# A change to a kernel

A Trainium2 kernel in raw Bass. Each change is traced through the code before it is run; then its result is given, and at the end why.

## The inputs

From the reference program:

~~~python
D_MODEL = 1024
BATCH = 1
SEQ = 512
DEPTH = 2
N_A_LAYERS = DEPTH // 2
N_B_LAYERS = DEPTH - N_A_LAYERS
SSM_EXPAND = 2
D_INNER = SSM_EXPAND * D_MODEL
SSM_HEAD_DIM = 64
SSM_HEADS = D_INNER // SSM_HEAD_DIM
SSM_GROUPS = 4
SSM_STATE = 128
CONV_WIDTH = 4
CHUNK = 256
CONV_DIM = D_INNER + 2 * SSM_GROUPS * SSM_STATE
SSM_IN_DIM = D_INNER + CONV_DIM + SSM_HEADS
MLA_HEADS = 16
QK_NOPE = 64
QK_ROPE = 32
V_HEAD = 64
Q_LORA = 384
KV_LORA = 256
ROPE_BASE = 10000.0
Q_BLOCK = 128
MLA_IN_DIM = Q_LORA + MLA_HEADS * V_HEAD
EPS = 1e-6
DEPTH_2 = 1
CHUNK_2 = 128
A_WIDTH = D_MODEL
A_HEADS = 8
A_HEAD_DIM = A_WIDTH // A_HEADS
B_WIDTH = D_MODEL
B_GROUPS = 16
B_GROUP_DIM = B_WIDTH // B_GROUPS
CONV_WIDTH_2 = 3
D_FF = ((8 * D_MODEL // 3 + 127) // 128) * 128
N_IN = 2 * A_WIDTH + 3 * B_WIDTH + 2 * D_MODEL
_drawn_inputs = setup_inputs
def setup_inputs(seed=0):
    out = dict(first_inputs(seed))
    for name, value in second_inputs(seed + 1).items():
        if name != "x":
            out[name + "_2"] = value
    return out
def setup_inputs(seed=0):
    import zlib
    import numpy as np
    out = dict(_drawn_inputs(seed))
    spreads = {}
    factors = {'g_pre': 3.906,
     'ssm_conv_b': 4.161,
     'ssm_g_out': 6.064,
     'kv_g_in': 8.0,
     'kv_g_latent': 8.0,
     'mla_g_q': 8.0,
     'g_final': 82.313,
     'sgu_norm_2': 100.375,
     'sgu_b_2': 92.041,
     'ffn2_norm_2': 20.116,
     'ssm_D': 2.926,
     'ffn1_norm_2': 8.0,
     'mix_norm_2': 3.879,
     'conv_w_2': 3.138,
     'w_proj_b_2': 3.172}
    for name, (base, spread) in spreads.items():
        noise = np.random.default_rng([zlib.crc32(name.encode()), seed]).standard_normal(out[name].shape)
        drawn = base * np.exp(spread * noise) if base else spread * noise
        out[name] = __import__('jax').numpy.asarray(drawn.astype(out[name].dtype))
    for name, factor in factors.items():
        out[name] = (out[name] * factor).astype(out[name].dtype)
    return out
~~~

## The kernel

This version passes the check below. Parts that the changes do not touch are left out, as marked.

~~~python
from collections import defaultdict
from contextlib import ExitStack
import numpy as np
import concourse.bass as bass
from concourse import mybir
F32 = mybir.dt.float32
F32R = mybir.dt.float32r
BF16 = mybir.dt.bfloat16
I32 = mybir.dt.int32
ACT = mybir.ActivationFunctionType
ALU = mybir.AluOpType
AX = mybir.AxisListType
D = 1024
S = 512
KT = D // 128
EPS = 1e-6
# ... lines 17 to 26 left out
MAGIC = 12582912.0
PI = float(np.float32(np.pi)) - 2e-7
# ... lines 29 to 35 stand in the diff
        ("kv_g_in", 8), ("kv_g_latent", 2), ("g_q", 3), ("g_final", 8), ("ffn1_norm", 8), ("mix_norm", 8),
        ("sgu_norm", 8), ("conv_w2", 24), ("ffn2_norm", 8), ("final_norm", 8), ("dt_bias", 1), ("A_log", 1),
# ... lines 38 to 93 left out
def ssm_steps():
    steps, due, gates, no = [], [], [], 0
    waiting, last = [], -1
    def tile(n, early=()):
# ... lines 98 to 100 left out
        side = list(early)
# ... lines 102 to 153 left out
    tile(1, [(1, ("mix", 0, 0)), (2, ("spread", 0)), (3, ("mix", 0, 1)), (5, ("mix", 0, 2)), (6, ("mix", 0, 3))])
# ... lines 155 to 159 left out
    tile(19, [(5, ("spread", 1)), (7, ("tok", 0))])
# ... lines 161 to 204 left out
    def up(self):
        self.n += 1
        return self.h
# ... lines 208 to 210 left out
        self.met = {}
    def wait_ge(self, sem, value):
        if self.met.get(sem.name, 0) < value:
            self.met[sem.name] = value
            self.engine.wait_ge(sem, value)
class Banks:
    def __init__(self):
        self.bank, self.full, self.empty, self.before, self.top = {}, {}, {}, {}, {}
    def place(self, key, bank, full, empty):
        self.bank[key], self.full[key], self.empty[key] = bank, full, empty
        self.before[key] = self.top.get(bank)
        self.top[bank] = key
# ... lines 223 to 229 left out
class Squares:
    def __init__(self):
        self.slot, self.square, self.folded, self.gone = {}, {}, {}, {}
        self.n, self.turn, self.last = 0, 0, [None, None]
    def add(self, key):
# ... lines 235 to 243 left out
        self.folded[key] = len(self.folded) + 1
# ... lines 245 to 247 left out
def build_in(nc, dr, out, top):
    def sem(name):
        return top.enter_context(nc.semaphore(name))
    def sb(name, shape, dt=F32, stack=top, side="right"):
        return stack.enter_context(nc.sbuf_tensor(name, shape, dt, side=side))
    def low(name, shape, dt, stack):
        return sb(name, shape, dt, stack, "left")
    wr = [low(f"wr{i}", [128, 1024], F32R, top) for i in range(NS)]
    wl = [low(f"wl{i}", [128, 1024], F32R, top) for i in range(NS)]
    XR = low("XR", [128, KT, S], F32R, top)
    XL = low("XL", [128, KT, S], F32R, top)
    raw = [sb(f"raw{i}", [128, 1024]) for i in range(NR)]
    H = sb("H", [128, KT, S])
    SQ = [sb(f"SQ{i}", [128, S]) for i in range(2)]
    ACC = sb("ACC", [128, S])
    TB = sb("TB", [128, S])
    RS = sb("RS", [128, S])
    cols, nv = vec_columns()
    vec = sb("vec", [128, nv])
    ident = sb("ident", [128, 128])
    ones = sb("ones", [128, 128])
    identb = sb("identb", [128, 128], BF16)
    mneg = sb("mneg", [128, 128], BF16)
# ... lines 271 to 276 stand in the diff
    SZ = [sb(f"SZ{i}", [128, S], F32, ph) for i in range(3)]
    DW = sb("DW", [128, KT, 32], F32, ph)
    ph2 = ExitStack()
    LL = [low(f"LL{i}", [128, 2, 1664], F32, ph2) for i in range(2)]
    BC = low("BC", [128, 2, S], F32, ph2)
    tri = low("tri", [128, S], F32, ph2)
    pick = low("pick", [128, 32], F32R, ph2)
    before = low("before", [128, 128], F32, ph2)
# ... lines 285 to 314 left out
    TQ = low("TQ", [128, S], F32, ph)
    RK = low("RK", [128, S], F32, ph)
    TA = low("TA", [128, S], F32, ph)
    TS = low("TS", [128, S], F32, ph)
    OT = low("OT", [128, S], F32, ph)
# ... lines 320 to 323 left out
    ph = ExitStack()
    HRS.append(low("ffn1HR", [128, FT, S], F32R, ph))
# ... lines 326 to 331 stand in the diff
    UG = low("UG", [128, 8, S], F32, ph2)
# ... lines 333 to 346 left out
    GAS.append([low(f"ffn2GA{i}", [128, S], F32, ph) for i in range(2)])
    UPS.append([low(f"ffn2UP{i}", [128, S], F32, ph) for i in range(2)])
    ph.close()
# ... lines 350 to 355 stand in the diff
    s_raw = [sem(f"s_raw{i}") for i in range(NR)]
# ... lines 357 to 359 left out
    s_hi, s_lo, s_unit = sem("s_hi"), sem("s_lo"), sem("s_unit")
# ... lines 361 to 366 stand in the diff
    a_step, v_step, g_step = Chain(sem("s_act_step")), Chain(sem("s_dve_step")), Chain(sem("s_pool_step"))
# ... lines 368 to 378 left out
    s_craw, s_kr, s_krope, s_ckhi, s_cklo = [sem("s_" + n) for n in ("craw", "kr", "krope", "ckhi", "cklo")]
    s_cqhi, s_cqlo = sem("s_cqhi"), sem("s_cqlo")
    s_rk, s_tq, s_sg, s_sgs, s_v, s_vt = sem("s_rk"), sem("s_tq"), sem("s_sg"), sem("s_sgs"), sem("s_v"), sem("s_vt")
# ... lines 382 to 385 left out
    s_hn, s_ga, s_gs, s_up, s_hg, s_hhi, s_hlo = [sem("s_" + n) for n in ("hn", "ga", "gs", "up", "hg", "hhi", "hlo")]
    s_vg, s_vsq, s_vgn, s_ug, s_ugg = [sem("s_" + n) for n in ("vg", "vsq", "vgn", "ug", "ugg")]
    s_mt, s_g1, s_gu, s_yahi, s_yalo = [sem("s_" + n) for n in ("mt", "g1", "gu", "yahi", "yalo")]
    s_c1, s_mid, s_cwx, s_ybhi, s_yblo = [sem("s_" + n) for n in ("c1", "mid", "cwx", "ybhi", "yblo")]
    s_e, s_es, s_proj, s_mg, s_mghi, s_mglo = [sem("s_" + n) for n in ("e", "es", "proj", "mg", "mghi", "mglo")]
# ... lines 391 to 395 left out
    unit = {name: i for i, name in enumerate(seq)}
    POOL_LO = range(unit["qa", 0], unit["qb", 3] + 1)
    DVE_HI = range(unit["qa", 0], unit["mla_out", 1] + 1)
# ... lines 399 to 414 stand in the diff
        return 8 * stage + t + 1
    sizes = {"g0": 4, "g1": 4, "g2": 4, "g3": 4, "kv": 8, "ck": 2, "cq": 3, "m1": 8, "m2": 8, "mx": 8, "f2": 8,
             "fin": 7}
    accs = {n: TB if n in ("g1", "g3", "m2") else ACC for n in ("x", *sizes)}
    sq = Squares()
# ... lines 420 to 428 left out
    bk = Banks()
# ... lines 430 to 470 left out
    bk.place("spread g3", 2, (s_spread, spreads["g3"] + 1), (s_ynorm, 16))
    ring = Ring([0, 1, 2, 4])
    for n in range(4):
# ... lines 474 to 493 stand in the diff
                     (s_vt, 4 * hf + i + 1))
# ... lines 495 to 500 left out
        for kind, g, i in pieces[h + 1]:
# ... lines 502 to 532 left out
    def place_ffn(f):
        ring = Ring([0, 1, 2, 4, 5, 6, 7] if f == 0 else [1, 2, 4, 5, 6, 7, 0])
        name = f"ffn{f + 1}"
        for j in range(2 * FT):
# ... lines 537 to 552 stand in the diff
            for p in range(2):
# ... lines 554 to 558 left out
                bk.place(("spread", p), b, (s_spread, spreads[f"fin{p}"] + 1), (s_fin, KT))
    place_ffn(0)
    for hf in range(2):
# ... lines 562 to 571 stand in the diff
            bk.place(("ug", j), ring.next(), whole("mix_in", j), (s_ug, j + 1))
# ... lines 573 to 625 left out
    def _(e):
# ... lines 627 to 643 left out
        def sums(key, at=0, bank=None):
            b = "sum " + (key if bank is None else bank)
            o = opened(b) if at == 0 else PB[bk.bank[b]]
            if key == "x":
                w.wait_ge(s_const, 3)
                w.wait_ge(s_xall, 1)
            else:
                w.wait_ge(s_fold, sq.folded[key, sizes[key] - 1])
            for i in range(4):
                m = e.matmul(o[:, at + i:at + i + 1], accs[key][:, 128 * i:128 * i + 128], ones[:, 0:1], start=True,
                             stop=True)
            m.then_inc(s_sums, 1)
        def spread(key):
            o = opened("spread " + key)
            w.wait_ge(*rooted[key])
            r4 = root_of.get(key, RN)
            for i in range(4):
                m = e.transpose(o[:, 128 * i:128 * i + 128], r4[:, i:i + 1].to_broadcast([128, 128]), ident[:, :])
            m.then_inc(s_spread, 1)
        def tile_of(key, name, n, xr, xl, k=KT, ready=None, side=None):
            o = opened(key)
            r, l = take(name, n)
            for t in range(k):
                if side is not None:
                    side(t)
                if ready is not None:
                    w.wait_ge(ready[0], ready[1] + t + 1)
                c = slice(128 * t, 128 * t + 128)
                m = three(o[:, :], r[:, c], l[:, c], xr[:, t, :], xl[:, t, :], t == 0, t == k - 1)
            m.then_inc(s_unit, 1)
# ... lines 674 to 741 left out
        def first_mixer():
# ... lines 743 to 745 left out
            for what, n, *more in steps:
                if what == "tile":
                    tile_of(("p", n), "ssm_in", n, XR, XL, ready=(s_xlo, 0) if n == 32 else None,
                            side=lambda t: [ssm_side(*x) for at, x in more[1] if at == t])
# ... lines 750 to 772 left out
        def latents():
            for k in range(4):
                r, l = take("kv_down", k)
                for t in (2 * k, 2 * k + 1):
# ... lines 777 to 800 stand in the diff
                    o = opened(("v", hf, i))
                    if i == 0:
                        r, l = take("ukv_v", hf)
# ... lines 804 to 877 left out
        def attention():
# ... lines 879 to 895 left out
            for n in range(3, 8):
                o = opened(("mo", n))
                r, l = take("mla_out", n)
                for t in range(KT):
                    w.wait_ge(s_xlo, tile_x(3, t))
                    c = slice(128 * t, 128 * t + 128)
                    m = three(o[:, :], r[:, c], l[:, c], XR[:, t, :], XL[:, t, :], t == 0, t == KT - 1)
                    if n == 7 and t < KT - 1:
                        m.then_inc(s_mlo, 1)
# ... lines 905 to 925 stand in the diff
                    r, l = take(name + "_out", 3 * c + n)
# ... lines 927 to 932 left out
        def early_sums(p):
            o = opened(("sum", p))
            w.wait_ge(s_fold, sq.folded["fin", 6])
# ... lines 936 to 978 left out
        def second_mixer():
            for hf in range(2):
                for k in range(4):
# ... lines 982 to 991 stand in the diff
                            tk = slice(128 * i, 128 * i + 128)
                            e.matmul(o[:, :], XR[:, t, tk], r[:, c], start=t == 0, stop=False)
                            e.matmul(o[:, :], XR[:, t, tk], l[:, c], start=False, stop=False)
# ... lines 995 to 1021 left out
                tile_of(("mx", n), "mix_out", n, MG[:, 0], MG[:, 1], ready=(s_mglo, 0))
# ... lines 1023 to 1030 left out
    def _(e):
# ... lines 1032 to 1044 left out
        def square(key, src, gain=1.0):
# ... lines 1046 to 1057 left out
        def gate(what, n):
            if what == "cgate":
                i = conv_no[n]
                dst = YN[:, n - 16, :] if n < 32 else BC[:, (n - 32) // 4, :]
# ... lines 1062 to 1070 left out
        def side(what, *m):
            if what == "prior":
                w.wait_ge(s_cm, 1)
                e.activation(HQ[:, :], CM[:, :], ACT.Copy).then_inc(s_hq, 1)
                w.wait_ge(s_hq, 1)
                for q in range(4):
                    o = e.activation(CH[0:32, 128 * q:128 * q + 128], HQ[32 * q:32 * q + 32, :].bitcast(F32), ACT.Copy)
                o.then_inc(s_chh, 1)
            elif what == "flip":
                w.wait_ge(*bk.full["flip"])
                e.activation(CMT[:, :, :].rearrange("p a b -> p (a b)"), PB[3][:, 128:256], ACT.Copy).then_inc(c.up(), 1)
                w.wait_ge(c.h, c.n)
                e.activation(NCT[:, :, :].rearrange("p a b -> p (a b)"), CMT[:, :, :].rearrange("p a b -> p (a b)"),
                             ACT.Copy, scale=-1.0)
                e.activation(DTT[:, :, :].rearrange("p a b -> p (a b)"), PB[3][:, 0:128], ACT.Copy).then_inc(s_nct, 1)
# ... lines 1086 to 1167 left out
        def latents():
# ... lines 1169 to 1179 left out
            for i, n in enumerate(MLA_ORDER):
                hi()
                if i == 0:
                    for t in range(2):
                        w.wait_ge(s_craw, t + 1)
                        w.wait_ge(s_rot, 1)
                        e.activation(CK[:, 0, t, :], craw[t], ACT.Copy, scale=col("kv_g_latent", t)).then_inc(s_ckhi, 1)
                        square(("ck", t), craw[t])
# ... lines 1188 to 1194 stand in the diff
                    e.activation(SG[:, n - 3, :], SG[:, n - 3, :], ACT.Silu).then_inc(s_sgs, 1)
            for hf in range(2):
# ... lines 1197 to 1203 stand in the diff
            b = bk.bank["pt", h, piece - 1]
# ... lines 1205 to 1274 left out
        def second_mixer():
            for hf in range(2):
                for k in range(4 + hf):
                    hi()
# ... lines 1279 to 1285 stand in the diff
                    e.activation(SQ[i % 2][:, :], part, ACT.Square, accum_out=vs[:, i, hf:hf + 1]).then_inc(s_vsq, 1)
# ... lines 1287 to 1351 left out
    def _(e):
# ... lines 1353 to 1371 left out
        def fold(*key):
            w.wait_ge(s_sq, sq.square[key])
            acc = accs[key[0]]
            if key[1] > 1:
                w.wait_ge(s_fold, sq.folded[key[0], key[1] - 1])
            i = sq.slot[key]
            e.tensor_tensor(acc[:, :], acc[:, :], SQ[i][:, :], ALU.add).then_inc(s_fold, 1)
        def x_lo(st, t, src, gain):
            w.wait_ge(s_xhi, tile_x(st, t))
            r = XR[:, t, :].bitcast(F32)
            if gain is None:
                e.tensor_tensor(XL[:, t, :], src, r, ALU.subtract).then_inc(s_xlo, 1)
            else:
                e.scalar_tensor_tensor(out=XL[:, t, :], in0=src, scalar=gain, in1=r, op0=ALU.mult,
# ... lines 1386 to 1391 stand in the diff
            for i in range(3):
                w.wait_ge(c.h, c.n)
                e.scalar_tensor_tensor(out=SS[:, k], in0=dst[:, k], scalar=1.0, in1=dst[:, k], op0=ALU.mult,
                                       op1=ALU.mult).then_inc(c.up(), 1)
                w.wait_ge(c.h, c.n)
                e.scalar_tensor_tensor(out=SS[:, k], in0=SS[:, k], scalar=-0.5, in1=SV[:, k], op0=ALU.mult,
                                       op1=ALU.mult).then_inc(c.up(), 1)
                w.wait_ge(c.h, c.n)
                m = e.scalar_tensor_tensor(out=dst[:, k], in0=SS[:, k], scalar=1.5, in1=dst[:, k], op0=ALU.add,
                                           op1=ALU.mult)
                m.then_inc(done if i == 2 and done is not None else c.up(), 1)
        def root(key, n=D):
            w.wait_ge(*bk.full["sum " + key])
            e.tensor_scalar(SV[:, :], PB[3][:, 0:4], 1.0 / n, EPS, ALU.mult, ALU.add).then_inc(s_sv, 1)
            w.wait_ge(s_sv, taken[key])
            newton(RN, s_root)
        def row_scale(key):
            b = bk.bank["spread " + key]
            w.wait_ge(*bk.full["spread " + key])
            e.tensor_copy(RS[:, :], PB[b][:, :]).then_inc(s_rs, 1)
        def sum_of(key, n):
            w.wait_ge(*bk.full["sum " + key])
            if key != "g0":
                w.wait_ge(s_groot, rooted[key][1] - 1)
            e.tensor_scalar(GV[:, :], PB[bk.bank["sum " + key]][:, 0:4], 1.0 / n, EPS, ALU.mult, ALU.add).then_inc(s_sv, 1)
# ... lines 1417 to 1464 left out
        def side(what, *m):
            if what == "xsum":
                root("x")
            elif what == "xscale":
                row_scale("x")
            elif what == "prior":
                w.wait_ge(*bk.full["prior"])
                e.tensor_copy(prior[:, :], PB[3][:, 0:1]).then_inc(s_pv, 1)
                w.wait_ge(s_pv, 1)
                e.tensor_scalar(CM[:, :], CM[:, :], prior[:, 0:1], None, ALU.add).then_inc(s_cm, 1)
                evict(16)
                w.wait_ge(s_hq, 1)
                e.tensor_tensor(T1[:, :], CM[:, :], HQ[:, :].bitcast(F32), ALU.subtract).then_inc(c.up(), 1)
                w.wait_ge(c.h, c.n)
                for q in range(4):
                    o = e.tensor_copy(CH[32:64, 128 * q:128 * q + 128], T1[32 * q:32 * q + 32, :])
                o.then_inc(s_chl, 1)
            elif what == "mix":
                g, k = m
                n = S - 128 * k
                w.wait_ge(*bk.full["mix", g, k])
                e.tensor_tensor(CB[g % 2][:, OFF[k]:OFF[k] + n], PB[bk.bank["mix", g, k]][:, 0:n], tri[:, 0:n],
                                ALU.mult).then_inc(s_cb, 1)
            elif what == "tok":
                t = m[0]
                j, h = t % 4, 2 * t
                w.wait_ge(*bk.full["tok", t])
                w.wait_ge(s_nct, 1)
                if t >= 4:
                    w.wait_ge(s_y, t - 3)
                e.tensor_tensor(XD[:, :, j, :].rearrange("p s (a d) -> p s a d", a=2),
                                PB[bk.bank["tok", t]][:, :].rearrange("p (s a d) -> p s a d", s=4, a=2),
                                DTT[:, :, h:h + 2].unsqueeze(3).to_broadcast([128, 4, 2, 64]), ALU.mult).then_inc(s_xd, 1)
            elif what == "gfold":
                fold(f"g{m[0]}", 3)
            elif what == "gsum":
                sum_of(f"g{m[0]}", 512)
            elif what == "gscale":
                key = f"spread g{m[0]}"
                w.wait_ge(*bk.full[key])
                for t in range(4 * m[0], 4 * m[0] + 4):
                    e.scalar_tensor_tensor(out=YN[:, t, :], in0=YN[:, t, :], scalar=col("g_out", t),
                                           in1=PB[bk.bank[key]][:, :], op0=ALU.mult, op1=ALU.mult).then_inc(s_ynorm, 1)
# ... lines 1508 to 1528 left out
        def residual(stage, n, key, half=False):
# ... lines 1530 to 1640 left out
        def latents():
            for k in range(4):
# ... lines 1643 to 1645 left out
                if k == 0:
# ... lines 1647 to 1663 stand in the diff
                        w.wait_ge(s_ckhi, t + 1)
                        e.scalar_tensor_tensor(out=CK[:, 1, t, :], in0=craw[t], scalar=col("kv_g_latent", t),
                                               in1=CK[:, 0, t, :].bitcast(F32), op0=ALU.mult,
                                               op1=ALU.subtract).then_inc(s_cklo, 1)
                if i == 1:
# ... lines 1669 to 1672 left out
                    e.tensor_copy(TA[96:128, :], TB[64:96, :]).then_inc(c.up(), 1)
                if i == 2:
                    w.wait_ge(c.h, c.n)
                    e.tensor_tensor(TS[64:128, :], TA[64:128, :], RS[64:128, :], ALU.mult).then_inc(c.up(), 1)
# ... lines 1677 to 1680 left out
                    e.tensor_tensor(OT[96:128, :], PB[2][96:128, :], TS[96:128, :], ALU.mult).then_inc(s_kr, 1)
                if i == 3:
                    w.wait_ge(s_kr, 1)
                    e.tensor_tensor(KH[0][64:96, :], KH[0][64:96, :], OT[64:96, :], ALU.add)
                    e.tensor_tensor(KH[0][96:128, :], KH[0][96:128, :], OT[96:128, :], ALU.subtract).then_inc(c.up(), 1)
                    w.wait_ge(c.h, c.n)
# ... lines 1687 to 1704 stand in the diff
                    e.tensor_tensor(craw[2 + n], o[:, :], RS[:, :], ALU.mult).then_inc(s_craw, 1)
# ... lines 1706 to 1709 left out
                    if n:
                        fold("cq", n)
                else:
# ... lines 1713 to 1718 stand in the diff
                    if i < 2:
# ... lines 1720 to 1722 left out
                    w.wait_ge(*bk.full["q", g, i])
                    w.wait_ge(s_tq, 1)
# ... lines 1725 to 1729 left out
                    e.tensor_tensor(qt[96:128, :], o[64:96, :], TA[64:96, :], ALU.mult).then_inc(s_qt, 1)
# ... lines 1731 to 1733 left out
                    else:
                        e.tensor_tensor(last[64:96, :], o[96:128, :], TA[96:128, :], ALU.mult)
                        e.tensor_tensor(last[96:128, :], o[96:128, :], TQ[96:128, :], ALU.mult).then_inc(s_qt, 1)
# ... lines 1737 to 1743 stand in the diff
                            w.wait_ge(s_sc, 4 * (h - 4) + 4)
                        e.tensor_tensor(KH[h % 4][0:64, :], o[64 * p:64 * p + 64, :], RK[64 * p:64 * p + 64, :],
                                        ALU.mult).then_inc(s_kh, 1)
        def attention():
            project(-1)
            for h in range(18):
                if h < 16:
# ... lines 1751 to 1753 left out
                    for i, b, at, full in ((3, 2, 0, 1), (2, 3, 0, 3), (0, 3, 384, 3), (1, 4, 0, 4)):
                        n = 128 * (i + 1)
                        w.wait_ge(s_sc, 4 * h + full)
# ... lines 1757 to 1797 left out
        def ffn_side(f, j):
            if f == 0 and j == 0:
# ... lines 1800 to 1831 stand in the diff
                lo()
                ffn_side(f, j)
                for i in ffn_turn(f, j):
                    up, t = i % 2, i // 2
# ... lines 1836 to 1842 stand in the diff
                    e.tensor_tensor(hu, o[:, :], RS[:, :], ALU.mult).then_inc(s_up, 1)
# ... lines 1844 to 1848 left out
            for n in range(KT):
                for _ in range(3):
                    lo()
                w.wait_ge(s_hn, 8)
# ... lines 1853 to 1855 left out
        def second_mixer():
            for hf in range(2):
                for k in range(4):
# ... lines 1859 to 1868 stand in the diff
            w.wait_ge(c.h, c.n)
            e.tensor_scalar(SV[:, :], vr[:, :], 1.0 / D, EPS, ALU.mult, ALU.add).then_inc(c.up(), 1)
# ... lines 1871 to 1876 left out
            for j in range(10):
                if 1 <= j < 8:
                    lo()
                if j >= 2:
                    k = j - 2
                    o = PB[bk.bank["mt", k]]
                    g1 = G1[k % 3]
                    w.wait_ge(*bk.full["mt", k])
                    w.wait_ge(s_bias, 16)
                    e.scalar_tensor_tensor(out=g1[:, :].rearrange("p (c q) -> p c q", c=4),
                                           in0=o[:, :].rearrange("p (c q) -> p c q", c=4), scalar=col("sgu_norm", k),
                                           in1=BB[:, 128 * k:128 * k + 128].unsqueeze(1).to_broadcast([128, 4, 128]),
                                           op0=ALU.mult, op1=ALU.add).then_inc(s_g1, 1)
                    w.wait_ge(s_g1, k + 1)
                    w.wait_ge(s_ugg, k + 1)
                    e.tensor_tensor(g1[:, :], g1[:, :], UG[:, k, :], ALU.mult).then_inc(s_gu, 1)
                    w.wait_ge(s_yahi, k + 1)
# ... lines 1894 to 1900 stand in the diff
                m = e.memset(TP[i][:, S + 1:S + 2], 0.0)
            m.then_inc(c.up(), 1)
            w.wait_ge(c.h, c.n)
            for j in range(8):
# ... lines 1905 to 1907 left out
                w.wait_ge(*bk.full["c1", j])
                e.tensor_tensor(C1[:, :], PB[bk.bank["c1", j]][:, :], RS[:, :], ALU.mult).then_inc(s_c1, 1)
                lo()
                w.wait_ge(s_c1, j + 1)
                w.wait_ge(*bk.full["mid", j])
                e.tensor_tensor(mid, PB[bk.bank["mid", j]][:, :], C1[:, :], ALU.mult).then_inc(s_mid, 1)
                w.wait_ge(s_mid, j + 1)
                e.tensor_tensor(mid, mid, RS[:, :], ALU.mult).then_inc(c.up(), 1)
                w.wait_ge(c.h, c.n)
                e.tensor_scalar(cw, TP[i][:, 0:S], col("conv_w2", 3 * j), None, ALU.mult).then_inc(c.up(), 1)
# ... lines 1918 to 1929 left out
            for j in range(8):
                for p in range(2):
# ... lines 1932 to 1934 left out
                    w.wait_ge(*bk.full["e", j, p])
                    e.tensor_tensor(x, PB[bk.bank["e", j, p]][:, :], RS[:, :], ALU.mult).then_inc(s_e, 1)
                    lo()
                    w.wait_ge(*bk.full["proj", j, p])
# ... lines 1939 to 1942 left out
                e.tensor_tensor(m, m, TP[j % 2][:, 0:S], ALU.add).then_inc(s_mg, 1)
                w.wait_ge(s_mghi, j + 1)
                e.tensor_tensor(MG[:, 1, j, :], m, MG[:, 0, j, :].bitcast(F32), ALU.subtract).then_inc(s_mglo, 1)
            for n in range(8):
                lo()
# ... lines 1948 to 1953 stand in the diff
        for t in range(KT):
            x_lo(0, t, H[:, t, :], col("g_pre0", t))
# ... lines 1956 to 1962 left out
        for t in range(1, KT):
# ... lines 1964 to 1966 left out
            e.tensor_tensor(ACC[:, :], ACC[:, :], xsq[t], ALU.add).then_inc(s_xall if t == KT - 1 else c.up(), 1)
# ... lines 1968 to 1987 left out
            e.tensor_scalar(RT[:, k], PB[bk.bank["sum", p]][:, 4 + 2 * p:6 + 2 * p], 1.0 / D, EPS, ALU.mult,
                            ALU.add).then_inc(c.up(), 1)
# ... lines 1990 to 1993 left out
            e.scalar_tensor_tensor(out=SV[:, k], in0=PB[bk.bank["sum", p]][:, k], scalar=1.0 / D, in1=RT[:, k],
                                   op0=ALU.mult, op1=ALU.add).then_inc(s_sv, 1)
# ... lines 1996 to 2021 left out
    def _(e):
# ... lines 2023 to 2055 left out
        def spread_decay(h):
# ... lines 2057 to 2060 left out
            if h >= 6:
                w.wait_ge(s_ll, h - 1)
# ... lines 2063 to 2069 stand in the diff
            if key in ("g1", "g2", "g3"):
                w.wait_ge(s_spread, spreads[key])
            e.tensor_scalar(dst[:, :].bitcast(I32), GV[:, :].bitcast(I32), -0.5, float(0x5F3759DF), ALU.mult,
                            ALU.add).then_inc(c.up(), 1)
            for i in range(3):
                w.wait_ge(c.h, c.n)
                e.tensor_tensor(GW[:, :], dst[:, :], dst[:, :], ALU.mult).then_inc(c.up(), 1)
                mul(GW, GW, GV)
                w.wait_ge(c.h, c.n)
# ... lines 2079 to 2089 stand in the diff
            e.tensor_tensor(H[:, n, 256:512], H[:, n, 256:512], RS[:, 256:512], ALU.mult).then_inc(s_poolfin, 1)
def lhs_tiles(w, cols):
# ... lines 2092 to 2111 left out
    f["mla_in"] = lhs_tiles(z["mla_w_in"][0], np.arange(1408))
    up = z["kv_w_up"].reshape(256, 16, 128)
# ... lines 2114 to 2181 left out
~~~

## The check

Each version is built for the chip and then run in the instruction-level simulator with its race detector on. The run must end, and the outputs must be finite and agree with the reference within bounds. A version can fail by a data race, a semaphore race, a deadlock, NaN or inf, wrong values, a read of memory that it has not written, or a refusal by the build. The simulator fills memory that was never written with NaN and refuses most reads of bytes that still belong to an earlier tile.

## Change 1, to the kernel above

~~~diff
--- before.py
+++ after.py
@@ -29,7 +29,7 @@
 OFF = [0, 512, 896, 1152]
 POFF = [0, 128, 384, 768]
 TOFF = [0, 512, 1024, 896]
-READY = [3, 1]
+READY = [3, 3]
 POOL_OUT = [0, 1]
 MLA_ORDER = [3, 4, 5, 6, 0, 1, 2, 7, 8, 9, 10]
 VECS = [("g_pre0", 8), ("g_pre1", 8), ("conv_w", 96), ("conv_b", 24), ("ssm_D", 16), ("g_out", 16),
@@ -271,6 +271,9 @@
     SV, SS, RN, RQ, RT, RP, GV, GW, GN = [sb(n, [128, 4]) for n in ("SV", "SS", "RN", "RQ", "RT", "RP", "GV", "GW",
                                                                      "GN")]
     gain2 = sb("gain2", [128, KT])
+    QP, QV, QS, QW = [sb(n, [128, 16]) for n in ("QP", "QV", "QS", "QW")]
+    QA, QB = [sb(n, [128, 32]) for n in ("QA", "QB")]
+    QT32 = [sb(f"QT32{i}", [128, 32]) for i in range(2)]
     PB = [top.enter_context(nc.psum_tensor(f"pb{i}", [128, S], F32)) for i in range(8)]
     ph = ExitStack()
     YN = sb("YN", [128, 16, S], F32, ph)
@@ -326,6 +329,7 @@
     HLS.append(low("ffn1HL", [128, FT, S], F32R, ph))
     GAS.append([low(f"ffn1GA{i}", [128, S], F32, ph) for i in range(2)])
     UPS.append([low(f"ffn1UP{i}", [128, S], F32, ph) for i in range(2)])
+    RX = low("RX", [128, S], F32, ph)
     ph.close()
     YA = low("YA", [128, 2, 8, S], F32R, ph)
     VG = low("VG", [128, 4, 1024], F32, ph2)
@@ -350,6 +354,12 @@
     xsq = [ACC[:, :], SQ[0][:, :], SQ[1][:, :], CV[0][:, :], CV[1][:, :], TB[:, :], CB[0][:, 0:512], CB[0][:, 512:1024]]
     X, Kk, C = [SZ[1][:, 128 * i:128 * i + 128] for i in range(3)]
     cum = nc.dram_tensor("cum", (1, 4, 32, 128), F32, kind="Internal").ap()
+    row_no = {n: i for i, n in enumerate(("kv", "ck", "cq", "first", "both", "mx", "f2"))}
+    rows = nc.dram_tensor("rows", (len(row_no), 16, 32), F32, kind="Internal").ap()
+    def row_of(key):
+        return rows[row_no[key]:row_no[key] + 1].rearrange("a b c -> a (b c)").to_broadcast([128, S])
+    def columns_of(key):
+        return rows[row_no[key]].rearrange("(c q) j -> (q j) c", q=4)
     def col(name, i=0):
         at = cols[name][0] + i
         return vec[:, at:at + 1]
@@ -361,6 +371,7 @@
     s_xhi, s_xlo = sem("s_xhi"), sem("s_xlo")
     s_res = sem("s_res")
     s_sq, s_fold, s_sums, s_sv = sem("s_sq"), sem("s_fold"), sem("s_sums"), sem("s_sv")
+    s_red, s_row4, s_rowout, s_rows, s_cols = [sem("s_" + n) for n in ("red", "row4", "rowout", "rows", "cols")]
     s_groot, s_root, s_spread, s_rs, s_vroot = [sem("s_" + n) for n in ("groot", "root", "spread", "rs", "vroot")]
     s_const, s_warm = sem("s_const"), sem("s_warm")
     s_xsq, s_xall = sem("s_xsq"), sem("s_xall")
@@ -399,16 +410,14 @@
     steps, last_gates, tail = ssm_steps()
     convs = [x[1] for x in steps if x[0] == "conv"]
     conv_no = {n: i for i, n in enumerate(convs)}
-    spreads = {n: i for i, n in enumerate(("x", "g0", "g1", "g2", "g3", "kv", "ck", "cq", "both", "first", "mix", "f2",
-                                           "fin0", "fin1"))}
-    sums_no = {n: i + 1 for i, n in enumerate(("x", "g0", "g1", "g2", "g3", "kv", "ck", "cq", "m1", "m2", "mx", "f2",
-                                               "fin0", "fin1"))}
-    rooted = {n: (s_root, i + 1) for i, n in enumerate(("x", "kv", "first", "both", "mx", "f2", "fin0", "fin1"))}
-    rooted.update({n: (s_groot, i + 1) for i, n in enumerate(("g0", "g1", "g2", "g3", "ck", "cq"))})
-    rooted["mix"] = rooted["mx"]
-    root_of = {"both": RQ, "ck": RT, **{n: GN for n in ("g0", "g1", "g2", "g3", "cq")}}
-    taken = {n: i + 1 for i, n in enumerate(("x", "g0", "g1", "g2", "g3", "kv", "ck", "cq", "m", "m2", "mx", "f2", "fin0",
-                                            "fin1"))}
+    spreads = {n: i for i, n in enumerate(("x", "g0", "g1", "g2", "g3", "fin0", "fin1"))}
+    sums_no = {n: i + 1 for i, n in enumerate(("x", "g0", "g1", "g2", "g3", "fin0", "fin1"))}
+    rooted = {n: (s_root, i + 1) for i, n in enumerate(("x", "fin0", "fin1"))}
+    rooted.update({n: (s_groot, i + 1) for i, n in enumerate(("g0", "g1", "g2", "g3"))})
+    root_of = {n: GN for n in ("g0", "g1", "g2", "g3")}
+    taken = {n: i + 1 for i, n in enumerate(("x", "g0", "g1", "g2", "g3", "fin0", "fin1"))}
+    reduced = {n: (s_red, i + 1) for i, n in enumerate(("kv", "ck", "cq", "m1", "m2", "mx", "f2"))}
+    row_at = {n: (s_rows, 16 * i + 16) for i, n in enumerate(("kv", "ck", "cq", "both", "first", "mx", "f2"))}
     def whole(name, n):
         return s_unit, unit[name, n] + 1
     def tile_x(stage, t):
@@ -474,20 +483,9 @@
         bk.place(("ob", n), ring.next(), whole("ssm_out_b", 2 * n + 1), (s_res, 5 + n))
     for n in range(3):
         bk.place(("kd", n), n, whole("kv_down", 3), (s_craw, n + 1) if n < 2 else (s_kr, 1))
-    bk.place("sum kv", 3, (s_sums, sums_no["kv"]), (s_sv, taken["kv"]))
     ring = Ring([4, 5, 6, 0, 1])
     for i, n in enumerate(MLA_ORDER):
         bk.place(("mi", n), ring.next(), whole("mla_in", n), (s_craw, 3 + n) if n < 3 else (s_sg, n - 2))
-        if i == 0:
-            bk.place("spread kv", 3, (s_spread, spreads["kv"] + 1), (s_rs, 2))
-        if i == 2:
-            bk.place("sum ck", 7, (s_sums, sums_no["ck"]), (s_sv, taken["ck"]))
-        if i == 5:
-            bk.place("spread ck", 7, (s_spread, spreads["ck"] + 1), (s_rk, 1))
-        if i == 8:
-            bk.place("sum cq", 3, (s_sums, sums_no["cq"]), (s_sv, taken["cq"]))
-        if i == 10:
-            bk.place("spread cq", 3, (s_spread, spreads["cq"] + 1), (s_tq, 1))
     for hf in range(2):
         for i in range(4):
             bk.place(("v", hf, i), ring.next(), (s_v, 3 * hf + i + 1) if i < 3 else whole("ukv_v", hf),
@@ -537,16 +535,6 @@
             up, t = j % 2, j // 2
             bk.place((name, up, t), ring.next(), whole(name + "_in", FT * up + t),
                      (s_up if up else s_ga, FT * f + t + 1))
-            if f == 0 and j == 1:
-                bk.place("sum m", 3, (s_sums, sums_no["m2"]), (s_sv, taken["m2"]))
-            if f == 0 and j == READY[0]:
-                bk.place("spread both", 3, (s_spread, spreads["both"] + 1), (s_rs, 3))
-            if f == 0 and j == READY[0] + 2:
-                bk.place("spread first", 3, (s_spread, spreads["first"] + 1), (s_hn, 8))
-            if f == 1 and j == 0:
-                bk.place("sum f2", 3, (s_sums, sums_no["f2"]), (s_sv, taken["f2"]))
-            if f == 1 and j == READY[1]:
-                bk.place("spread f2", 3, (s_spread, spreads["f2"] + 1), (s_rs, 5))
         for c in range(KT if f == 0 else KT - 1):
             bk.place((name, 2, c), ring.next(), whole(name + "_out", 3 * c + 2), (s_res, 16 * (f + 1) + c + 1))
         if f == 1:
@@ -562,10 +550,6 @@
         for i in range(4):
             bk.place(("vg", hf, i), ((4, 5, 6, 7), (0, 1, 2, 4))[hf][i], whole("mix_v", 4 * hf + 3),
                      (s_vg, 4 * hf + i + 1))
-        if hf == 0:
-            bk.place("sum mx", 3, (s_sums, sums_no["mx"]), (s_sv, taken["mx"]))
-        else:
-            bk.place("spread mix", 3, (s_spread, spreads["mix"] + 1), (s_rs, 4))
     ring, mring = Ring([5, 6, 7]), Ring([0, 1, 2, 4])
     for j in range(10):
         if j < 8:
@@ -777,24 +761,11 @@
                     w.wait_ge(s_xlo, tile_x(1, t))
                     for n in range(3):
                         o = opened(("kd", n)) if t == 0 else PB[n]
-                        if t == 7 and n == 2:
-                            sums("kv")
                         c = slice(384 * (t % 2) + 128 * n, 384 * (t % 2) + 128 * n + 128)
                         m = three(o[:, :], r[:, c], l[:, c], XR[:, t, :], XL[:, t, :], t == 0, t == 7)
                 m.then_inc(s_unit, 1)
-            def side(i):
-                if i == 0:
-                    spread("kv")
-                if i == 2:
-                    sums("ck")
-                if i == 5:
-                    spread("ck")
-                if i == 8:
-                    sums("cq")
-                if i == 10:
-                    spread("cq")
-            for i, n in enumerate(MLA_ORDER):
-                tile_of(("mi", n), "mla_in", n, XR, XL, ready=(s_xlo, 16), side=lambda t: side(i) if t == 7 else None)
+            for n in MLA_ORDER:
+                tile_of(("mi", n), "mla_in", n, XR, XL, ready=(s_xlo, 16))
             w.wait_ge(s_cklo, 2)
             for hf in range(2):
                 for i in range(4):
@@ -905,21 +876,9 @@
                 m.then_inc(s_unit, 1)
         def ffn(f):
             name = f"ffn{f + 1}"
-            def side(j):
-                if f == 0 and j == 1:
-                    sums("m1", 0, "m")
-                    sums("m2", 4, "m")
-                if f == 0 and j == READY[0]:
-                    spread("both")
-                if f == 0 and j == READY[0] + 2:
-                    spread("first")
-                if f == 1 and j == 0:
-                    sums("f2")
-                if f == 1 and j == READY[1]:
-                    spread("f2")
             for j in range(2 * FT):
                 tile_of((name, j % 2, j // 2), name + "_in", FT * (j % 2) + j // 2, XR, XL,
-                        ready=(s_xlo, 32 if f == 0 else 48), side=lambda t: side(j) if t == 7 else None)
+                        ready=(s_xlo, 32 if f == 0 else 48))
             for c in range(KT if f == 0 else KT - 1):
                 o = opened((name, 2, c))
                 for n in range(3):
@@ -982,10 +941,6 @@
                     r, l = take("mix_v", 4 * hf + k)
                     for t in (2 * k, 2 * k + 1):
                         c = slice(512 * (t % 2), 512 * (t % 2) + 512)
-                        if t == 6 and hf == 0:
-                            sums("mx")
-                        if t == 6 and hf == 1:
-                            spread("mix")
                         w.wait_ge(s_xlo, tile_x(5, t))
                         for i in range(4):
                             o = opened(("vg", hf, i)) if t == 0 else PB[bk.bank["vg", hf, i]]
@@ -1188,7 +1143,7 @@
                 if n < 3:
                     w.wait_ge(s_craw, 3 + n)
                     e.activation(CQ[:, 0, n, :], craw[2 + n], ACT.Copy, scale=col("g_q", n)).then_inc(s_cqhi, 1)
-                    w.wait_ge(s_sums, sums_no["ck"])
+                    w.wait_ge(*reduced["ck"])
                     square(("cq", n), craw[2 + n])
                 else:
                     w.wait_ge(s_sg, n - 2)
@@ -1197,7 +1152,7 @@
                 hi()
                 for i in range(4):
                     w.wait_ge(*bk.full["v", hf, i])
-                    w.wait_ge(s_groot, 5)
+                    w.wait_ge(s_cols, 16)
                     e.activation(VT[:, i, 512 * hf:512 * hf + 512], PB[bk.bank["v", hf, i]][:, :], ACT.Copy,
                                  scale=RT[:, i:i + 1]).then_inc(s_vt, 1)
         def turned(h, piece, c0, c1):
@@ -1279,7 +1234,7 @@
                 for i in range(4):
                     part = VG[:, i, 512 * hf:512 * hf + 512]
                     w.wait_ge(*bk.full["vg", hf, i])
-                    w.wait_ge(*rooted["mx"])
+                    w.wait_ge(s_cols, 32)
                     e.activation(part, PB[bk.bank["vg", hf, i]][:, :], ACT.Gelu_apprx_tanh,
                                  scale=RN[:, i:i + 1]).then_inc(s_vg, 1)
                     w.wait_ge(s_vg, 4 * hf + i + 1)
@@ -1386,6 +1341,45 @@
                                        op1=ALU.subtract).then_inc(s_xlo, 1)
         def then(sem_, last):
             return sem_ if last else c.up()
+        def mean_row(key, n, scratch):
+            w.wait_ge(s_fold, sq.folded[key, sizes[key] - 1])
+            e.transpose(scratch[:, :], accs[key][:, :]).then_inc(c.up(), 1)
+            w.wait_ge(c.h, c.n)
+            e.tensor_reduce(QP[:, :], scratch[:, :].rearrange("p (b j) -> p b j", j=32), AX.X, ALU.add).then_inc(c.up(), 1)
+            w.wait_ge(c.h, c.n)
+            for q in range(4):
+                m = e.tensor_copy(scratch[0:32, 16 * q:16 * q + 16], QP[32 * q:32 * q + 32, :])
+            m.then_inc(c.up(), 1)
+            w.wait_ge(c.h, c.n)
+            e.tensor_reduce(QV[0:32, :], scratch[0:32, 0:64].rearrange("p (q b) -> p b q", q=4), AX.X,
+                            ALU.add).then_inc(s_red, 1)
+            w.wait_ge(*reduced[key])
+            if n is not None:
+                e.tensor_scalar(QV[0:32, :], QV[0:32, :], 1.0 / n, EPS, ALU.mult, ALU.add).then_inc(c.up(), 1)
+                w.wait_ge(c.h, c.n)
+        def row_root(dst):
+            e.tensor_scalar(dst[0:32, 0:16].bitcast(I32), QV[0:32, :].bitcast(I32), -0.5, float(0x5F3759DF), ALU.mult,
+                            ALU.add).then_inc(c.up(), 1)
+            for i in range(3):
+                w.wait_ge(c.h, c.n)
+                e.scalar_tensor_tensor(out=QS[0:32, :], in0=dst[0:32, 0:16], scalar=1.0, in1=dst[0:32, 0:16],
+                                       op0=ALU.mult, op1=ALU.mult).then_inc(c.up(), 1)
+                w.wait_ge(c.h, c.n)
+                e.scalar_tensor_tensor(out=QS[0:32, :], in0=QS[0:32, :], scalar=-0.5, in1=QV[0:32, :], op0=ALU.mult,
+                                       op1=ALU.mult).then_inc(c.up(), 1)
+                w.wait_ge(c.h, c.n)
+                e.scalar_tensor_tensor(out=dst[0:32, 0:16], in0=QS[0:32, :], scalar=1.5, in1=dst[0:32, 0:16],
+                                       op0=ALU.add, op1=ALU.mult).then_inc(c.up(), 1)
+            w.wait_ge(c.h, c.n)
+        def send_row(key, src):
+            k = row_no[key]
+            if k >= 2:
+                w.wait_ge(s_rowout, 16 * (k - 1))
+            e.transpose(QT32[k % 2][0:32, :], src[0:32, :]).then_inc(s_row4, 1)
+        def row_norm(key, n):
+            mean_row(key, n, SQ[0])
+            row_root(QA)
+            send_row(key, QA)
         def newton(dst, done, k=slice(0, 4)):
             e.tensor_scalar(dst[:, k].bitcast(I32), SV[:, k].bitcast(I32), -0.5, float(0x5F3759DF), ALU.mult,
                             ALU.add).then_inc(c.up(), 1)
@@ -1647,17 +1641,16 @@
                     after_residual(7, "kv", 1, "kv_g_in")
                 if k == 1:
                     fold("kv", 7)
+                    row_norm("kv", D)
                 if k == 3:
                     for i in range(6):
                         x_lo(2, i, H[:, i, :], col("g_pre1", i))
-                    root("kv")
             for t in range(6, KT):
                 x_lo(2, t, H[:, t, :], col("g_pre1", t))
             for i, n in enumerate(MLA_ORDER):
                 lo()
                 if i == 0:
-                    row_scale("kv")
-                    w.wait_ge(s_rs, 2)
+                    w.wait_ge(*row_at["kv"])
                     w.wait_ge(*whole("kv_down", 3))
                     for t in range(2):
                         e.tensor_tensor(craw[t], PB[t][:, :], RS[:, :], ALU.mult).then_inc(s_craw, 1)
@@ -1687,18 +1680,9 @@
                     for k in range(1, 4):
                         e.tensor_copy(KH[k][64:128, :], KH[0][64:128, :]).then_inc(s_krope, 1)
                 if i == 2:
-                    sum_of("ck", 256)
-                if i == 5:
-                    w.wait_ge(*bk.full["spread ck"])
-                    e.tensor_copy(RK[:, :], PB[7][:, :]).then_inc(s_rk, 1)
-                if i == 8:
-                    sum_of("cq", 384)
-                if i == 10:
-                    w.wait_ge(*bk.full["spread cq"])
-                    w.wait_ge(s_krope, 3)
-                    e.tensor_tensor(TQ[:, :], PB[3][:, :], TB[:, :], ALU.mult)
-                    e.tensor_tensor(TA[64:128, :], PB[3][64:128, :], TA[64:128, :], ALU.mult)
-                    e.tensor_copy(TS[96:128, :], PB[3][96:128, :]).then_inc(s_tq, 1)
+                    row_norm("ck", 256)
+                if i == 7:
+                    row_norm("cq", 384)
                 o = PB[bk.bank["mi", n]]
                 w.wait_ge(*bk.full["mi", n])
                 if n < 3:
@@ -1713,6 +1697,11 @@
                     e.tensor_tensor(SG[:, n - 3, :], o[:, :], RS[:, :], ALU.mult).then_inc(s_sg, 1)
             for hf in range(2):
                 lo()
+            w.wait_ge(*row_at["cq"])
+            w.wait_ge(s_krope, 3)
+            e.tensor_tensor(TQ[:, :], OT[:, :], TB[:, :], ALU.mult)
+            e.tensor_tensor(TA[64:128, :], OT[64:128, :], TA[64:128, :], ALU.mult)
+            e.tensor_copy(TS[96:128, :], OT[96:128, :]).then_inc(s_tq, 1)
         def project(h):
             for kind, g, i in pieces[h + 1]:
                 if kind == "q":
@@ -1737,7 +1726,7 @@
                 else:
                     o = PB[bk.bank["k", g, i]]
                     w.wait_ge(*bk.full["k", g, i])
-                    w.wait_ge(s_rk, 1)
+                    w.wait_ge(*row_at["ck"])
                     for p in range(2):
                         h = 4 * g + 2 * i + p
                         if h >= 4:
@@ -1800,32 +1789,28 @@
                 fold("m1", 7)
                 fold("m2", 7)
             if f == 0 and j == 1:
-                w.wait_ge(s_sums, sums_no["m2"])
-                e.tensor_scalar(SV[:, :], PB[3][:, 0:4], 1.0 / D, EPS, ALU.mult, ALU.add).then_inc(s_sv, 1)
-                w.wait_ge(s_sv, taken["m"])
-                newton(RN, s_root)
-                w.wait_ge(*rooted["first"])
-                e.tensor_tensor(RP[:, :], RN[:, :], RN[:, :], ALU.mult).then_inc(c.up(), 1)
-                w.wait_ge(c.h, c.n)
-                e.tensor_tensor(RP[:, :], RP[:, :], PB[3][:, 4:8], ALU.mult).then_inc(s_sv, 1)
-                w.wait_ge(s_sv, taken["m2"])
-                e.tensor_scalar(SV[:, :], RP[:, :], 1.0 / D, EPS, ALU.mult, ALU.add).then_inc(c.up(), 1)
-                w.wait_ge(c.h, c.n)
-                newton(RQ, None)
-                w.wait_ge(c.h, c.n)
-                e.tensor_tensor(RQ[:, :], RQ[:, :], RN[:, :], ALU.mult).then_inc(s_root, 1)
-            if f == 0 and j == READY[0]:
-                row_scale("both")
+                mean_row("m1", D, SQ[0])
+                row_root(QA)
+                send_row("first", QA)
+                e.tensor_tensor(QW[0:32, :], QA[0:32, 0:16], QA[0:32, 0:16], ALU.mult).then_inc(c.up(), 1)
+                w.wait_ge(c.h, c.n)
+                mean_row("m2", None, SQ[1])
+                e.tensor_tensor(QV[0:32, :], QV[0:32, :], QW[0:32, :], ALU.mult).then_inc(c.up(), 1)
+                w.wait_ge(c.h, c.n)
+                e.tensor_scalar(QV[0:32, :], QV[0:32, :], 1.0 / D, EPS, ALU.mult, ALU.add).then_inc(c.up(), 1)
+                w.wait_ge(c.h, c.n)
+                row_root(QB)
+                e.tensor_tensor(QB[0:32, 0:16], QB[0:32, 0:16], QA[0:32, 0:16], ALU.mult).then_inc(c.up(), 1)
+                w.wait_ge(c.h, c.n)
+                send_row("both", QB)
             if f == 0 and READY[0] + 2 <= j < READY[0] + 6:
-                w.wait_ge(*bk.full["spread first"])
+                w.wait_ge(*row_at["first"])
                 for n in (2 * (j - READY[0] - 2), 2 * (j - READY[0] - 2) + 1):
-                    e.scalar_tensor_tensor(out=H[:, n, :], in0=H[:, n, :], scalar=col("g_final", n), in1=PB[3][:, :],
+                    e.scalar_tensor_tensor(out=H[:, n, :], in0=H[:, n, :], scalar=col("g_final", n), in1=RX[:, :],
                                            op0=ALU.mult, op1=ALU.mult).then_inc(s_hn, 1)
             if f == 1 and j == 0:
                 fold("f2", 7)
-                root("f2")
-            if f == 1 and j == READY[1]:
-                row_scale("f2")
+                row_norm("f2", D)
         def ffn(f, gain):
             name = f"ffn{f + 1}"
             for j in range(2 * FT):
@@ -1836,7 +1821,7 @@
                     ga, hu = GAS[f][t % 2][:, :], UPS[f][t % 2][:, :]
                     o = PB[bk.bank[name, up, t]]
                     w.wait_ge(*bk.full[name, up, t])
-                    w.wait_ge(s_rs, 3 if f == 0 else 5)
+                    w.wait_ge(*row_at["both" if f == 0 else "f2"])
                     if not up:
                         e.tensor_tensor(ga, o[:, :], RS[:, :], ALU.mult).then_inc(s_ga, 1)
                         continue
@@ -1859,10 +1844,8 @@
                     lo()
                     if k == 0 and hf == 0:
                         fold("mx", 7)
-                    if k == 3 and hf == 0:
-                        root("mx")
-                    if k == 3 and hf == 1:
-                        row_scale("mix")
+                    if k == 1 and hf == 0:
+                        row_norm("mx", D)
             lo()
             w.wait_ge(s_vsq, 8)
             e.tensor_tensor(vr[:, :], vs[:, :, 0], vs[:, :, 1], ALU.add).then_inc(c.up(), 1)
@@ -1894,7 +1877,7 @@
                     e.tensor_tensor(YA[:, 1, k, :], g1[:, :], YA[:, 0, k, :].bitcast(F32), ALU.subtract).then_inc(s_yalo, 1)
                 if j < 8:
                     w.wait_ge(*bk.full["ug", j])
-                    w.wait_ge(s_rs, 4)
+                    w.wait_ge(*row_at["mx"])
                     e.tensor_tensor(UG[:, j, :], PB[bk.bank["ug", j]][:, :], RS[:, :], ALU.mult).then_inc(s_ug, 1)
             for i in range(2):
                 e.memset(TP[i][:, 0:1], 0.0)
@@ -1948,6 +1931,8 @@
                 residual(3, n, ("mx", n))
                 after_residual(n, "f2", 6, "ffn2_norm")
         e.memset(RQ[:, :], 0.0).then_inc(s_warm, 1)
+        for q in (QA, QB):
+            e.memset(q[:, :], 0.0).then_inc(c.up(), 1)
         for i in range(2):
             e.memset(U[i][:, 0:3], 0.0).then_inc(c.up(), 1)
         w.wait_ge(s_vec, 16)
@@ -2063,7 +2048,7 @@
             e.dma_start(DB[h % 2][:, :].rearrange("p (a b) -> p a b", a=4),
                         cum[:, :, h, :].to_broadcast([128, 4, 128])).then_inc(s_db[h % 2], 16)
         ahead = {"g0": range(4, 16), "g1": range(16, 28), "g2": range(28, 32)}
-        for key, dst in (("g0", GN), ("g1", GN), ("g2", GN), ("g3", GN), ("ck", RT), ("cq", GN)):
+        for key, dst in (("g0", GN), ("g1", GN), ("g2", GN), ("g3", GN)):
             for h in ahead.get(key, ()):
                 spread_decay(h)
             w.wait_ge(s_sv, taken[key])
@@ -2079,11 +2064,38 @@
                 e.tensor_scalar(GW[:, :], GW[:, :], -0.5, 1.5, ALU.mult, ALU.add).then_inc(c.up(), 1)
                 w.wait_ge(c.h, c.n)
                 e.tensor_tensor(dst[:, :], dst[:, :], GW[:, :], ALU.mult).then_inc(s_groot if i == 2 else c.up(), 1)
+        def row_out(key):
+            k = row_no[key]
+            w.wait_ge(s_row4, k + 1)
+            e.dma_start(rows[k], QT32[k % 2][0:16, :]).then_inc(s_rowout, 16)
+        def row_in(key, dst):
+            w.wait_ge(s_rowout, 16 * row_no[key] + 16)
+            e.dma_start(dst[:, :], row_of(key)).then_inc(s_rows, 16)
+        def cols_in(key, dst):
+            with nc.allow_non_contiguous_dma(reason="a column of four from a row"):
+                e.dma_start(dst[:, :], columns_of(key)).then_inc(s_cols, 16)
+        row_out("kv")
+        row_in("kv", RS)
+        row_out("ck")
+        row_in("ck", RK)
+        cols_in("ck", RT)
+        row_out("cq")
+        row_in("cq", OT)
         for j in POOL_LO:
             w.wait_ge(s_lo, j)
             w.wait_ge(s_hi, j + 1)
             e.tensor_tensor(wl[j % NS][:, 0:width(j)], raw[j % NR][:, 0:width(j)],
                             wr[j % NS][:, 0:width(j)].bitcast(F32), ALU.subtract).then_inc(s_lo, 1)
+        row_out("first")
+        row_out("both")
+        row_in("both", RS)
+        row_in("first", RX)
+        row_out("mx")
+        w.wait_ge(s_rowout, 16 * row_no["mx"] + 16)
+        cols_in("mx", RN)
+        row_in("mx", RS)
+        row_out("f2")
+        row_in("f2", RS)
         w.wait_ge(s_prescale, len(POOL_OUT))
         w.wait_ge(s_lastrow, 1)
         for i, n in enumerate(POOL_OUT):
~~~

### Trace

1. Hunks in order.
 - READY[1] becomes 3. New tiles QP, QV, QS, QW [128,16], QA, QB and QT32[0..1] [128,32]; RX [128,512] joins the ffn1 stack.
 - A DRAM tensor `rows` (7,16,32), `row_of`, `columns_of`; semaphores s_red, s_row4, s_rowout, s_rows, s_cols.
 - The tables for spreads, sums and roots shrink; `reduced` and `row_at` are new.
 - Bank 3 and bank 7 placements for sums and spreads go, and the tensor-engine `side` calls with them.
 - ACT waits move to `reduced["ck"]` and s_cols 16 and 32.
 - DVE gains `mean_row`, `row_root`, `send_row`, `row_norm`, and reads RS, RK, OT, RX behind s_rows.
 - Pool drops the ck and cq roots and gains `row_out`, `row_in`, `cols_in`.

2. Does the reduction give the right token order? `e.transpose(scratch, accs)` works in 32×32 blocks, as the Trainium skill's Vector page says, so scratch[32a+j, 32b+i] = acc[32a+i, 32b+j]. The first reduce gives QP[32a+j, b]. The four copies place quadrant q at columns 16q, and the second reduce gives QV[j,b], the sum for token 32b+j. After transposing QA, QT32[b,j] fills rows[k] as [b][j], linear index 32b+j. `columns_of` takes b = 4c+q to partition 32q+j, column c: token 128c+32q+j. Both forms agree with RS and RT.

3. Is any byte read unwritten? `send_row` transposes all 32 columns of QA or QB; columns 16..31 come from the added memsets, and columns 0..15 from `row_root`. Only partitions 0..31 are read. RX, RK, OT and RT are filled by DMA before a waiting read. This closes.

4. Is SQ[0] as scratch raced by ACT? For kv, the next squares are ck, which need s_craw, and DVE gives that after `row_norm("kv")`. For ck, the cq squares wait on `w.wait_ge(*reduced["ck"])`; s_red rises on the last reduce, which is the last reader of scratch. For mx, ACT writes SQ only after s_cols 32, which follows the row. m1 and m2 use SQ[0] and SQ[1] with their squares already folded. This holds.

5. Are QT32 slots reused safely? k=2 waits s_rowout 16, k=3 waits 32, k=4 waits 48, k=5 waits 64, k=6 waits 80. Slot k%2 was last read by DMA k-2, whose total is 16(k-1). At k=4, Pool had waited 48 in `row_in("cq")` before it issued the "first" DMA, so no later increment helps reach 48. The values match.

6. Can Pool block the rest? The order is kv, ck, cq, then the POOL_LO loop, then first and both. The cq row needs DVE at i == 7 of the mla_in tiles, whose low parts DVE makes itself with `lo()`. The `v` tiles follow with DVE `lo()`, then `w.wait_ge(*row_at["cq"])`. ACT's wait on s_cols 16 follows the ck row. After the qb units, the low parts of the mla_out units are made by DVE, and its residuals lead to "first". No cycle shows.

7. Is RS overwritten under a reader? kv: DVE's earlier RS reads precede `send_row`, and Pool waits on s_row4 and s_rowout. both: the last SG multiplications precede ffn1 on DVE. mx and f2: the prior RS reads precede the respective `row_norm` on DVE. Closed on the printed readers.

8. Does s_rowout admit confusion with first and both in flight? `row_out("first")` waits s_row4 4 and issues; `row_out("both")` waits s_row4 5 and issues with no completion wait between. `row_in("both", RS)` waits 16*4+16 = 80, the whole sum of five DMAs, so nothing can fill in for a missing part. `row_in("first", RX)` needs 64, already covered by 80. Safe here.

9. The same question for s_rows. Issue order is kv (16), ck (32), cq (48), both (64), first (80), mx (96), f2 (112), matching `row_at`.
 - kv: DVE waits 16 before it produces the ck row, so ck cannot be in flight then.
 - ck and cq can overlap, yet DVE first waits 48, the full sum; the later `row_at["ck"]` wait of 32 is skipped through `met`.
 - both and first: the lines are `row_in("both", RS)` and `row_in("first", RX)`, adjacent. After the first is issued, the only wait in the second is s_rowout >= 64, and Pool has already waited for 80. So both DMAs are in flight with s_rows at 48, each adding 16.

10. Who waits on the intermediate value? In ffn, f = 0: `w.wait_ge(*row_at["both" if f == 0 else "f2"])` is s_rows >= 64, followed by `e.tensor_tensor(ga, o[:, :], RS[:, :], ALU.mult)`. Let ten engines finish "both" and six finish "first": 48+10+6 = 64, and the wait passes with part of RS still holding the mla row. The Trainium skill's DMA page describes exactly this: a DMA's sixteen engines finish independently, and two DMAs in flight on one semaphore let the later one's early completions fill the count; it also gives no write ordering from using one queue. Could anything delay "first" until DVE has passed 64? No Pool wait on a DVE event stands between the two lines, and `row_at["first"]` (80) is reached by DVE only later, at j = 5. The suspicion does not close.

11. The remaining places. s_cols: ck's 16 is consumed by ACT in the `v` loop long before mx's DMA, which depends on later work. mx's `cols_in` and `row_in` use different semaphores. RX has a single 2048-byte fill, guarded by 80, the full sum. RN for mx is written by DMA after the mx row landed, guarded for ACT by s_cols 32.

12. Weighing: arithmetic, scratch reuse and slot reuse hold, and no cycle appears. The fault is the wait for 64 on s_rows, which increments of either of two unordered DMAs can meet on every run's issue order. The accompanying RS read is a possible data race or stale value, but the semaphore fault is the root. The forecast is a semaphore race; the remaining doubt is whether the checker treats DMAs on one Pool queue as ordered.

Verdict before the run: it fails with a semaphore race (chance of passing: 22 in 100).

### Result

The version failed with a semaphore race.

~~~text
SemaphoreRace: DVE (I-13937) waits for semaphore $131 s_rows >= 64, which can be met by Pool (I-15856) (incremented it to 64) and also by Pool (I-15857) (incremented it to 80): on hardware the wait may pass after either.
~~~

## Trying a fix

Step 10 found it: Pool's I-15856 is likely "both" (s_rows to 64), I-15857 "first" (to 80), and DVE's I-13937 the ffn wait. Pool must wait for 64 between them. The same slip on s_rowout, against `send_row("mx")` waiting for 64, needs its own wait.

~~~diff
--- before.py
+++ after.py
@@ -2088,6 +2088,8 @@
                             wr[j % NS][:, 0:width(j)].bitcast(F32), ALU.subtract).then_inc(s_lo, 1)
         row_out("first")
+        w.wait_ge(s_rowout, 16 * row_no["first"] + 16)
         row_out("both")
         row_in("both", RS)
+        w.wait_ge(*row_at["both"])
         row_in("first", RX)
         row_out("mx")
~~~

Pool issues "first" into RX only after s_rows has its four counted DMAs, so its increment comes after all that DVE's 64 counts. The s_rowout wait orders "both" after "first" likewise. Neither wait needs a later DVE event, so no cycle is expected, and no tile or count changes. The doubt is a fault hidden by the first: an overwrite of RS or RX against a left-out reader, or wrong values. A pass is the likelier outcome. Chance of passing: 77 in 100.

The patched version passed the check.

The pass confirms the two waits together; neither was tested alone, and nothing ran on a chip. The `s_rows` wait cures the fault and gives up the overlap of the two loads. That `s_rowout` "needs its own wait" is false: `row_in("both", RS)` already holds Pool to 80, and DVE awaits that row before `send_row("mx")`, so all five stores have landed before that wait begins. That wait only adds order, between the stores of "first" and "both".

## Why change 1 failed

The rule that decides: a DMA's increment that a wait does not count must come after the wait, or after those it counts, unless the full sum has already been waited for. Step 10 gives the reason from the Trainium skill's DMA page. The message's 64 and 80 are the totals of "both" and "first" in `row_at`, and neither order holds between them. Before the change DVE filled RS itself in `row_scale("both")`, awaited through `s_rs`, and read the "first" row from bank 3, so no DMA was in flight for either. By that page a chip could also multiply with a partly stale RS (not run).

The trace in hindsight. Step 9 put both loads in flight from 48, and step 10 decided the case. The result settles the doubt of step 12 for this case: the increments of these two loads on one Pool queue are not taken as ordered. Step 5 gives the k=5 wait of 64 on `s_rowout` without asking whether "first" and "both" could mix there; Pool's wait for 80 before it loads "both", which DVE then awaits, closes that even without the wait that the patched version adds. Steps 6 and 7 rest partly on left-out lines about the residuals and other RS readers. No second fault was named.

To carry over. Where a change puts several DMAs on one semaphore, check each wait for an intermediate total: it is safe only if the later DMA cannot be in flight until the earlier one has landed or the wait has passed, or if the full sum has already been waited for, by the waiting engine or by one whose later work it has awaited.
